# A change to a kernel

A Trainium2 kernel in raw Bass. Each change is traced through the code before it is run; then its result is given, and at the end why.

## The inputs

From the reference program:

~~~python
D_MODEL = 1024
BATCH = 1
SEQ = 1024
DEPTH = 2
DEC_BATCH = 8
DEC_SEQ = 16
PAST_LEN = 128
CHUNK = 64
N_MIXERS = 2
N_A = (DEPTH + 1) // 2
N_B = DEPTH // 2
H_A = 4
DK = D_MODEL // (2 * H_A)
DV = D_MODEL // H_A
QK_W = H_A * DK
V_W = H_A * DV
A_PROJ = 2 * QK_W + 2 * V_W + 2 * H_A
GATE_CAP = 15.0
F_BIAS = 3.0
MLP_CHUNK = 128
G_B = 4
MLP_INNER = 2 * D_MODEL
DG = MLP_INNER // G_B
D_FF = -(-8 * D_MODEL // (3 * 256)) * 256
EPS = 1e-6
kernel_name = 'hybrid_mlstm_chunkmlp_stream_step'
_drawn_inputs = setup_inputs
def setup_inputs(seed: int = 0) -> dict:
    key = jax.random.key(seed)
    ks = jax.random.split(key, 24)
    f32 = jnp.float32
    nrm = lambda k, s, sc: jax.random.normal(k, s, f32) * sc
    a_b_gate = jnp.concatenate([
        nrm(ks[8], (N_A, H_A), 0.1),
        F_BIAS + nrm(ks[9], (N_A, H_A), 0.5)], axis=-1)
    return {
        'x_prompt': nrm(ks[0], (BATCH, SEQ, D_MODEL), 1.0),
        'x_sample': nrm(ks[1], (DEC_BATCH, DEC_SEQ, D_MODEL), 1.0),
        'state_C': nrm(ks[2], (DEC_BATCH, N_A, H_A, DV, DK), 0.1),
        'state_n': nrm(ks[3], (DEC_BATCH, N_A, H_A, DK), 0.5),
        'state_m': nrm(ks[4], (DEC_BATCH, N_A, H_A), 0.5),
        'g_mix': 1.0 + nrm(ks[5], (DEPTH, D_MODEL), 0.02),
        'g_ffn': 1.0 + nrm(ks[6], (DEPTH, D_MODEL), 0.02),
        'g_final': 1.0 + nrm(ks[7], (D_MODEL,), 0.02),
        'a_w_in': nrm(ks[10], (N_A, D_MODEL, A_PROJ), D_MODEL ** -0.5),
        'a_b_gate': a_b_gate,
        'a_g_out': 1.0 + nrm(ks[11], (N_A, V_W), 0.02),
        'a_w_out': nrm(ks[12], (N_A, V_W, D_MODEL), V_W ** -0.5),
        'b_w_in': nrm(ks[13], (N_B, D_MODEL, 2 * MLP_INNER), D_MODEL ** -0.5),
        'b_g_v': 1.0 + nrm(ks[14], (N_B, MLP_INNER), 0.02),
        'b_w_s': nrm(ks[15], (N_B, G_B, MLP_CHUNK, MLP_CHUNK), MLP_CHUNK ** -0.5),
        'b_b_s': 1.0 + nrm(ks[16], (N_B, G_B, MLP_CHUNK), 0.02),
        'b_w_out': nrm(ks[17], (N_B, MLP_INNER, D_MODEL), MLP_INNER ** -0.5),
        'f_w_gu': nrm(ks[18], (DEPTH, D_MODEL, 2 * D_FF), D_MODEL ** -0.5),
        'f_w_down': nrm(ks[19], (DEPTH, D_FF, D_MODEL), D_FF ** -0.5),
    }
def setup_inputs(seed=0):
    import zlib
    import numpy as np
    out = dict(_drawn_inputs(seed))
    spreads = {}
    factors = {'g_ffn': 2.974, 'g_final': 2.865, 'a_g_out': 4.658, 'b_g_v': 2.786, 'b_b_s': 5.418}
    for name, (base, spread) in spreads.items():
        noise = np.random.default_rng([zlib.crc32(name.encode()), seed]).standard_normal(out[name].shape)
        drawn = base * np.exp(spread * noise) if base else spread * noise
        out[name] = __import__('jax').numpy.asarray(drawn.astype(out[name].dtype))
    for name, factor in factors.items():
        out[name] = (out[name] * factor).astype(out[name].dtype)
    return out
~~~

## The kernel

This version passes the check below. Parts that the changes do not touch are left out, as marked.

~~~python
from contextlib import ExitStack
import concourse.bass as bass
import concourse.mybir as mybir
from concourse.alu_op_type import AluOpType as ALU
ACT = mybir.ActivationFunctionType
F32 = mybir.dt.float32
F32R = mybir.dt.float32r
P = 128
D = 1024
KD = D // P
SEQ = 1024
DEC_B, DEC_S = 8, 16
NT = (SEQ + DEC_B * DEC_S) // P
NP = SEQ // P
TOK = NT * P
NG = 3
TG = TOK // NG
TPG = NT // NG
H, DK, DV = 4, 128, 256
QK_W, V_W = H * DK, H * DV
A_PROJ = 2 * QK_W + 2 * V_W + 2 * H
CAP = 15.0
# ... lines 23 to 27 left out
EPS = 1e-6
# ... lines 29 to 32 left out
Q_A, Q_M, Q_WI, Q_EMT, Q_WS, Q_DECAY, NQ = 0, 1, 2, 3, 4, 5, 6
# ... lines 34 to 39 left out
    def count(self, i, u, add=0):
# ... lines 41 to 93 left out
def u_pieces(i):
    return (U_PIECES_LAST, U_FREES_LAST) if type(i) is int and i == NF // 4 - 1 else (U_PIECES, U_FREES)
def splits_after(n):
    done = sum(v for k, v in SPLITS_AFTER.items() if k < n)
    return P_ORDER[done:done + SPLITS_AFTER.get(n, 0)]
LAST_K = KD - 1
PLAIN_NORMS = [0, 2]
def hi_done(n, g, k):
    return KD * NG * PLAIN_NORMS.index(n) + BY_GROUP.index((g, k)) + 1
def lo_done(n, g, k):
# ... lines 104 to 111 stand in the diff
def taken(t):
    mine = TICKETS[t] in BY_ACT
    return sum((x in BY_ACT) == mine for x in TICKETS[:t + 1])
NTICK = len(TICKETS)
N_ACT = sum(x in BY_ACT for x in TICKETS)
N_DVE = NTICK - N_ACT
def build(nc, x_prompt, x_sample, state_C, state_n, state_m, g_mix, g_ffn, g_final,
# ... lines 119 to 122 left out
    with ctx:
        def sb(name, shape, dt=F32, stack=ctx):
            return stack.enter_context(nc.sbuf_tensor(name, shape, dt))
        def sem(name):
            return ctx.enter_context(nc.semaphore(name))
# ... lines 128 to 131 left out
        ident = sb("ident", [P, P])
        ones = sb("ones", [P, P])
        gains = sb("gains", [P, G_ALL])
        r_tok = gains[:, 0:NT]
        tri = sb("tri", [P, P])
        tri_s = sb("tri_s", [P, P])
        eps_t = sb("eps_t", [P, 1])
# ... lines 139 to 176 left out
        with ExitStack() as part:
# ... lines 178 to 180 left out
            qT = pa("qT", [P, TOK])
            v_tok = pa("v_tok", [P, NT, DV + 1])
            sig_o = pa("sig_o", [P, 2, TOK])
            dmat = pa("dmat", [P, NT, P])
            qw = pa("qw", [P, TOK])
# ... lines 186 to 191 left out
            num = pa("num", [P, NT, DV + 1])
            c_nat = pa("c_nat", [P, 2, DEC_B, DK])
            with ExitStack() as sub:
                state = sb("state", [P, NT, DV + 1], F32, sub)
                c_smp = sb("c_smp", [P, DEC_B, DV + 1], F32, sub)
            with ExitStack() as sub:
                h_hi = sb("h_hi", [P, 2, TOK], F32R, sub)
            hold_h = pa("hold_h", [P, (NT + DEC_B) * (DV + 1)])
            pack = pa("pack", [P, H, NQ, NT])
            cur = pa("cur", [P, NQ, NT])
# ... lines 202 to 204 left out
            b_mem = pa("b_mem", [P, DEC_B])
            n_nat = pa("n_nat", [DEC_B, DK])
            g_bias = pa("g_bias", [2 * H, 1])
            g_h = pa("g_h", [P, 2])
            nstat = pa("nstat", [P, 6, NT])
# ... lines 210 to 217 stand in the diff
        q_blk = kT[:, 0:DEC_B * P].rearrange("p (b t) -> p b t", b=DEC_B)
        h_tail = hold_h[:, (NT + DEC_B) * (DV + 1) - 4 * P:(NT + DEC_B) * (DV + 1)]
        blk, blk_last, last = (h_tail[:, k * P:(k + 1) * P] for k in range(3))
        reset = h_tail[0:H * NT, 3 * P:4 * P]
        small = num_flat[:, 0:8 * H * NT].rearrange("p (q h c) -> p q h c", q=8, h=H)
        gtok = num_flat[:, 8 * H * NT:8 * H * NT + NT * 2 * H].rearrange("p (c g) -> p c g", c=NT)
        gT = qT
        aT = qw
        h_f = dmat[:, :, :].rearrange("p c t -> p (c t)")
        with ExitStack() as part:
            vs = sb("vs", [P, NT, NF, P], F32, part)
        with ExitStack() as part:
# ... lines 230 to 242 left out
            with ExitStack() as sub:
                rstd_b = sb("rstd_b", [P, TOK], F32, sub)
        t_tail = t_b[:, :, :].rearrange("p a t -> p (a t)")[:, G_B * P:2 * TG]
        first_block = t_tail[:, 0:G_B * DEC_S].rearrange("p (g s) -> p g s", g=G_B)
        mv = t_tail[:, 64:64 + 2 * NT].rearrange("p (c s) -> p c s", c=NT)
# ... lines 248 to 253 stand in the diff
            return ps[b % 8][:, 0:n]
        const_ok = sem("const_ok")
        x_loaded = [sem(f"x_loaded{g}") for g in range(NG)]
        rows_loaded = sem("rows_loaded")
        small_loaded = sem("small_loaded")
# ... lines 259 to 277 left out
        dve_step = sem("dve_step")
        act_step = sem("act_step")
        pool_step = sem("pool_step")
        gt_mm, gt_act, gt_scaled, gt_tr, gate_pe, gate_dve, gate_act = (
            sem(x) for x in ("gt_mm", "gt_act", "gt_scaled", "gt_tr", "gate_pe", "gate_dve", "gate_act"))
# ... lines 283 to 290 stand in the diff
        stored = sem("stored")
        g_scaled = [sem(f"g_scaled{x}") for x in range(2)]
        s_scaled = [sem(f"s_scaled{x}") for x in range(2)]
        g_silu = [sem(f"g_silu{x}") for x in range(2)]
        h_full = [sem(f"h_full{x}") for x in range(2)]
# ... lines 296 to 314 left out
        def tok(t, g):
            return t[..., g * TG:(g + 1) * TG]
        def tiles(ap):
            return ap.rearrange("p (c t) -> p c t", c=TPG)
# ... lines 319 to 332 left out
        def _(sp):
            def load(phase, i, u, src, width=P):
# ... lines 335 to 341 left out
                sp.dma_start(dst, src).then_inc(raw_loaded[r], 16)
            a_in = a_w_in[0].rearrange("(k p) n -> p k n", p=P)
            for g in range(NG):
                for c in range(TPG * g, TPG * g + TPG):
                    src = x_prompt[0, c * P:(c + 1) * P, :] if c < NP else x_sample.rearrange("b s d -> (b s) d")
                    sp.dma_start(x_in[:, c, :], src).then_inc(x_loaded[g], 16)
                if g == 0:
                    for at, src, n in ((G_MIX, g_mix.rearrange("l (k p) -> (l k) p", p=P), 2 * KD),
# ... lines 350 to 353 left out
                        sp.dma_start(gain_rows[at:at + n, :], src).then_inc(rows_loaded, 16)
                    sp.wait_ge(raw_clear, 1)
                    load(W_GATES, 0, 0, a_in[:, :, A_PROJ - 2 * H:A_PROJ], 2 * H)
            sp.dma_start(m_in[:, :], state_m[:, 0, :].unsqueeze(1).to_broadcast([DEC_B, DEC_S, H]))\
# ... lines 358 to 362 left out
            n_in = state_n[:, 0].rearrange("b h d -> h b d")
            n_to = n_sample[:, 0].rearrange("b h d -> h b d")
            def head(h):
                def load_vo(u):
                    at = 2 * QK_W + (u % 2) * P + (V_W if u >= 4 else 0)
# ... lines 368 to 377 stand in the diff
                    sp.wait_ge(c_stored, h * (16 * 5) + 1)
                for j in range(2):
                    sp.dma_start(c_nat[:, j, :, :], c_in[bass.ds(h, 1), j].rearrange("o v b d -> (o v) b d"))\
                        .then_inc(c_loaded, 16)
                sp.dma_start(n_nat[:, :], n_in[bass.ds(h, 1)].rearrange("o b d -> (o b) d")).then_inc(n_loaded, 16)
                load_vo(4)
                load_vo(5)
                for u in range(6, 8):
                    load(W_HEADS, h, u, a_out[bass.ds(h * 2 + (u - 6), 1)].rearrange("o p n -> (o p) n"))
                sp.wait_ge(t_act, h * N_ACT + taken(ticket("cfin")))
                sp.dma_start(C_prompt[0, 0].rearrange("h (j v) d -> h v j d", j=2)[bass.ds(h, 1)]
                             .rearrange("o v j d -> (o v) j d"), c_out[:, 0:2, :]).then_inc(c_stored, 16)
                sp.dma_start(n_prompt[0, 0].rearrange("h (d o) -> h d o", o=1)[bass.ds(h, 1)]
                             .rearrange("a d o -> (a d) o"), c_out[:, 2, 0:1]).then_inc(c_stored, 16)
                sp.wait_ge(t_dve, h * N_DVE + taken(ticket("un")))
# ... lines 393 to 395 left out
                sp.dma_start(n_to[bass.ds(h, 1)].rearrange("o b d -> (o b) d"), n_nat[:, :]).then_inc(c_stored, 16)
# ... lines 397 to 399 left out
            def ffn(layer, before):
# ... lines 401 to 405 left out
                def load_down(i, c):
                    sp.dma_start(w_raw[c][:, :, :].rearrange("p k n -> p (k n)"),
                                 down[bass.ds(step(i, 2, c), 1)].rearrange("o p n -> (o p) n")).then_inc(f_loaded[c], 16)
# ... lines 409 to 470 left out
            sp.dma_start(rstd_b[:, :], rstd_kept.to_broadcast([P, TOK])).then_inc(b_rstd_back, 16)
# ... lines 472 to 487 left out
        def _(pool):
# ... lines 489 to 531 left out
            def split_unit(phase, i, u, slot_free=None):
# ... lines 533 to 542 left out
                nc.gpsimd.tensor_tensor(w_lo[s][:, :, :], w_raw[r][:, :, :], w_hi[s][:, :, :].bitcast(F32),
                                        ALU.subtract).then_inc(split, 1)
# ... lines 545 to 548 left out
            def ffn(layer):
                def lower(i, pos, src):
                    pool.wait_ge(left_hi, prepared(layer, i, pos))
                    nc.gpsimd.tensor_tensor(left(layer, w_lo, pos), src, left(layer, w_hi, pos).bitcast(F32),
                                            ALU.subtract).then_inc(left_lo, 1)
# ... lines 554 to 604 left out
        def _(pe):
# ... lines 606 to 631 left out
            def row_sums(n, b=6):
                for c in range(NT):
                    pe.wait_ge(summed, NG * n + c // TPG + 1)
# ... lines 635 to 638 left out
            for c in range(NT):
# ... lines 640 to 643 left out
                if c % TPG == 0:
                    pe.wait_ge(x_loaded[c // TPG], 16 * TPG)
# ... lines 646 to 670 left out
            def gates_sums():
                pe.wait_ge(gate_dve, 1)
# ... lines 673 to 675 left out
                ins.then_inc(gate_pe, 1)
            def gates_max():
                pe.wait_ge(gate_dve, 2)
                pe.transpose(ps[6][0:H * NT, 0:P], small[:, 2, :, :].rearrange("p h c -> p (h c)"), ident[:, :])\
                    .then_inc(gate_pe, 1)
                pe.wait_ge(gate_dve, 3)
                pe.transpose(ps[6][:, P:P + H * NT], aT[0:H * NT, P:2 * P], ident[0:H * NT, 0:H * NT])\
                    .then_inc(gate_pe, 1)
            def gates_last():
                pe.wait_ge(gate_dve, 4)
                for c0, c1, m in ((0, NP, last), (NP, NT, blk_last)):
                    ins = pe.matmul(by_head(6, 2 * P)[:, :, c0:c1], m[:, :], cm[:, :, c0:c1], start=True, stop=True)
                ins.then_inc(gate_pe, 1)
            def gates_decay():
                pe.wait_ge(gate_dve, 5)
# ... lines 691 to 696 stand in the diff
                    sum_all(0, 0, 4)
                elif n == 1:
                    sum_all(0, 1, 4)
                    sum_all(0, 2, 4)
                elif n == 2:
                    pe.wait_ge(r_ready, NG)
# ... lines 703 to 710 left out
            def head(h):
                first = type(h) is int
                def turn(n):
                    if n < 3:
                        pe.wait_ge(a_evac, h * 6 + 3 + n + 1)
                        src = tok(kT[:, :], n)
                    else:
                        pe.wait_ge(a_vtmp, h * 6 + (n - 3) + 1)
                        src = v_tmp[:, (n % 2) * TG:(n % 2 + 1) * TG]
# ... lines 720 to 746 left out
                def wait_bank(t):
                    if t >= 8:
                        if TICKETS[t - 8] in BY_ACT:
                            pe.wait_ge(t_act, h * N_ACT + taken(t - 8))
                        else:
                            pe.wait_ge(t_dve, h * N_DVE + taken(t - 8))
                    elif t < 3:
                        pe.wait_ge(a_sig, h * 3 + t + 1)
                    elif t < 6:
# ... lines 756 to 768 stand in the diff
                    for c in range(g * TPG, (g + 1) * TPG):
                        ins = pe.matmul(bank(t)[:, (c % TPG) * P:(c % TPG + 1) * P], kT[:, c * P:(c + 1) * P],
                                        qT[:, c * P:(c + 1) * P], start=True, stop=True)
                    ins.then_inc(t_pe, 1)
                pe.wait_ge(c_loaded, h * 32 + 32)
                pe.wait_ge(n_loaded, h * 16 + 16)
                wait_bank(ticket("nt"))
                for k in range(4):
                    t = ticket("ctr", k)
                    wait_bank(t)
                    for b in range(2):
                        for j in range(2):
                            ins = pe.transpose(ps[t % 8][:, (2 * b + j) * P:(2 * b + j + 1) * P],
                                               c_nat[:, j, 2 * k + b, :], ident[:, :])
                    ins.then_inc(t_pe, 1)
                t = ticket("nt")
                pe.transpose(ps[t % 8][:, 0:DEC_B], n_nat[:, :], ident[0:DEC_B, 0:DEC_B]).then_inc(t_pe, 1)
                for c in range(NP):
                    t = ticket("u", c)
                    wait_bank(t)
                    pe.matmul(bank(t, DV + 1), k_tok[:, c, :], v_tok[:, c, :], start=True, stop=True)\
                        .then_inc(t_pe, 1)
                pe.wait_ge(a_kb, h + 1)
                for j in range(2):
                    for half in range(2):
                        t = ticket("us", 2 * j + half)
                        wait_bank(t)
                        pe.matmul(ps[t % 8][:, :], v_tok[:, NP, j * P:(j + 1) * P],
                                  k_blk[:, 4 * half:4 * half + 4, :], start=True, stop=True).then_inc(t_pe, 1)
                t = ticket("un")
                wait_bank(t)
                pe.matmul(ps[t % 8][0:DEC_B, 0:DK], b_mem[:, :], k_tok[:, NP, :], start=True, stop=True)\
                    .then_inc(t_pe, 1)
                t = ticket("cfin")
                wait_bank(t)
                pe.wait_ge(t_dve, h * N_DVE + taken(ticket("u", NP - 1)))
                for j in range(2):
                    ins = pe.transpose(ps[t % 8][:, j * P:(j + 1) * P], state[:, NP, j * P:(j + 1) * P], ident[:, :])
                ins.then_inc(t_pe, 1)
                for c in range(NT):
                    t = ticket("pv", c)
                    wait_bank(t)
                    if c == NP:
                        pe.wait_ge(a_qblk, h + 1)
                    pe.matmul(bank(t, DV + 1), dmat[:, c, :], v_tok[:, c, :], start=True, stop=False)
                    if c < NP:
                        ins = pe.matmul(bank(t, DV + 1), qw[:, c * P:(c + 1) * P], state[:, c, :],
                                        start=False, stop=True)
                    else:
                        for b in range(DEC_B):
                            ins = pe.matmul(bank(t, DV + 1), q_blk[:, b, :], c_smp[:, b, :],
                                            start=False, stop=(b == DEC_B - 1))
                    ins.then_inc(t_pe, 1)
                pe.wait_ge(split, W_HEADS.count(h, 5, 1))
                def o_piece(g):
                    t = ticket("o", g)
# ... lines 825 to 831 stand in the diff
                        for c in range(TPG):
                            ins = pe.transpose(bank(t)[:, c * P:(c + 1) * P],
                                               num[:, g * TPG + c, j * P:(j + 1) * P], ident[:, :])
                        ins.then_inc(t_pe, 1)
# ... lines 836 to 843 stand in the diff
                    pe.wait_ge(a_hlo, h * 6 + 2 * g + 2)
                    for j in range(KD):
                        n = KD * g + j
                        if n < 6:
                            wait_bank(max(t for t in range(NTICK) if t % 8 == n) + 8)
                        else:
                            pe.wait_ge(wd_add, h * 24 + n + 1)
                        for a in range(2):
                            ins = passes(bank(n % 6), W_HEADS.slots[6 + a], [j], lambda k: tok(h_hi[:, a, :], g),
                                         lambda k: tok(h_lo[:, a, :], g), a == 0, a == 1,
# ... lines 854 to 858 left out
            def ffn(layer, n, bank_free):
# ... lines 860 to 879 left out
                def sum_first(g):
                    pe.wait_ge(summed, NG * n + g + 1)
                    pe.matmul(bank(7 - g), ones[:, :], tok(rstd_f[:, :], g), start=True, stop=True).then_inc(r_sum, 1)
# ... lines 883 to 1042 left out
            for c in range(NT):
                for half in range(2):
# ... lines 1045 to 1050 left out
                    pe.wait_ge(n_full, KD * (c // TPG + 1))
# ... lines 1052 to 1056 left out
        def _(act):
            def norm(n, gain, added, dst, squares_free=None, b=7):
# ... lines 1059 to 1061 left out
                for g, k in BY_GROUP:
                    added(g, k)
                    out, says = (xn_hi, n_hi) if n < 4 else (x_gain, n_full)
                    act.activation(tok(out[:, k, :], g), tok(xT[:, k, :], g), ACT.Copy,
                                   scale=gains[:, gain + k:gain + k + 1]).then_inc(says, 1)
# ... lines 1067 to 1083 left out
            def turned(g, k):
                if k == 0:
# ... lines 1086 to 1093 left out
                    act.wait_ge(xt_dve, TPG * (g + 1))
                    act.wait_ge(xt_act, TPG * (g + 1))
            norm(0, G_MIX, turned, rstd_a, lambda: act.wait_ge(xt_pe, 2 * NT), 4)
            for g in range(NG):
                act.wait_ge(gt_rms, g + 1)
                if g == 0:
                    act.wait_ge(small_loaded, 32)
                    act.activation(g_bias[:, :], g_bias[:, :], ACT.Copy, scale=1.0 / CAP).then_inc(act_step, 1)
                    act.wait_ge(act_step, 1)
                act.activation(tok(gT[0:2 * H, :], g), bank(GATE_BANKS[g])[0:2 * H, :], ACT.Tanh, bias=g_bias[:, :],
                               scale=1.0 / CAP).then_inc(gt_act, 1)
            act.wait_ge(gt_scaled, 2)
            act.activation(small[:, 1, :, :], small[:, 1, :, :], ACT.Exp, scale=-1.0).then_inc(act_step, 1)
            act.wait_ge(act_step, 2)
# ... lines 1108 to 1114 stand in the diff
                    act.wait_ge(a_tr, h * 9 + 3 + n + 1)
                    g, j = n % 3, n // 3
                    act.activation(v_tok[:, g * TPG:(g + 1) * TPG, j * P:(j + 1) * P], tiles(bank(6 + (3 + n) % 2)),
                                   ACT.Copy).then_inc(a_vtok, 1)
# ... lines 1119 to 1127 stand in the diff
                    act.wait_ge(t_pe, h * NTICK + t + 1)
                    act.activation(c_smp[:, 2 * k:2 * k + 2, 0:DV],
                                   ps[t % 8][:, :].rearrange("p (b v) -> p b v", b=2), ACT.Copy).then_inc(t_act, 1)
                t = ticket("nt")
                act.wait_ge(t_pe, h * NTICK + t + 1)
                act.activation(c_smp[:, :, DV], ps[t % 8][:, 0:DEC_B], ACT.Copy).then_inc(t_act, 1)
                t = ticket("cfin")
                act.wait_ge(t_dve, h * N_DVE + taken(ticket("u", NP - 1)))
                act.wait_ge(c_stored, h * 80 + 1)
                act.activation(c_out[:, 2, 0:1], state[:, NP, DV:DV + 1], ACT.Copy).then_inc(act_step, 1)
                act.wait_ge(t_pe, h * NTICK + t + 1)
                act.activation(c_out[:, 0:2, :], ps[t % 8][:, 0:DV].rearrange("p (j v) -> p j v", j=2), ACT.Copy)\
                    .then_inc(t_act, 1)
                for c in range(NT):
                    act.wait_ge(t_dve, h * N_DVE + taken(ticket("pv", c)))
# ... lines 1143 to 1152 stand in the diff
                    act.activation(tok(sig_o[:, 1, :], g), bank(t), ACT.Sigmoid).then_inc(t_act, 1)
            def ffn(layer, n, gain, added, free):
                def round_left(i, pos, src, *slot_free):
                    act.wait_ge(*slot_free)
                    act.activation(left(layer, w_hi, pos), src, ACT.Copy).then_inc(left_hi, 1)
                def round_first(pos, *slot_free):
# ... lines 1159 to 1161 left out
                def block_hi(q):
                    for k in range(KD):
                        added(LAST_GROUP[q], k)
                        act.activation(xs_hi[:, q // 2, block_of(k // KH, q), k % KH, :], quart(xT[:, k, :], q),
                                       ACT.Copy, scale=gains[:, gain + k:gain + k + 1]).then_inc(x_his, 1)
                def squares(g):
                    act.activation(sq_ffn[g], tok(xT[:, :, :], g), ACT.Square).then_inc(squared, 1)
# ... lines 1169 to 1205 left out
                def keep_p1(i, kind):
                    for s in range(2):
# ... lines 1208 to 1211 left out
                        act.activation(piece_of(hg_hi32, s, 0), bank(4 * s, QT), ACT.Copy).then_inc(p1_kept, 1)
# ... lines 1213 to 1256 left out
                for s in range(2):
                    act.wait_ge(x_diff, 2 * layer + s + 1)
                    for k in range(KH):
                        t1 = xs_lo32[:, s, X_T1, k, :]
                        act.activation(t1, t1, ACT.Copy, scale=gains[:, gain + k:gain + k + 1]).then_inc(x_t1, 1)
# ... lines 1262 to 1293 left out
            act.activation(rs_v[:, :, 0], mv[:, :, 1], ACT.Sqrt, bias=eps_t[:, :]).then_inc(ln_root, 1)
# ... lines 1295 to 1337 left out
            for c in range(NT):
                act.wait_ge(yt_pe, 2 * c + 2)
                act.activation(y_out[:, c, D // 2:D], ps[(2 * c + 1) % 8][:, :], ACT.Copy,
                               scale=r_tok[:, c:c + 1]).then_inc(yt_act, 1)
        @block.vector
        def _(dve):
# ... lines 1344 to 1349 left out
            def add_up(n, g):
# ... lines 1351 to 1355 left out
                dve.tensor_tensor(tok(ss[:, :], g), sq[:, 0, :], sq[:, 1, :], ALU.add).then_inc(summed, 1)
            def lower(n, gain, g, k):
                dve.wait_ge(n_hi, hi_done(n, g, k))
                dve.scalar_tensor_tensor(tok(xn_lo[:, k, :], g), tok(xT[:, k, :], g), gains[:, gain + k:gain + k + 1],
                                         tok(xn_hi[:, k, :], g).bitcast(F32), ALU.mult, ALU.subtract).then_inc(n_lo, 1)
            def invert(n, dst):
                for g in range(NG):
                    add_up(n, g)
                for g in range(NG):
                    dve.wait_ge(r_root, NG * n + g + 1)
                    dve.reciprocal(tok(dst[:, :], g), tok(dst[:, :], g)).then_inc(r_ready, 1)
                dve.wait_ge(r_ready, NG * (n + 1))
            def block_lo(layer, gain, q, k):
                at = (slice(None), q // 2, block_of(k // KH, q), k % KH, slice(None))
                dve.wait_ge(x_his, 40 * layer + KD * q + k + 1)
                dve.scalar_tensor_tensor(xs_lo[at], quart(xT[:, k, :], q), gains[:, gain + k:gain + k + 1],
                                         xs_hi[at].bitcast(F32), ALU.mult, ALU.subtract).then_inc(x_los, 1)
            def turned(g):
                for c in range(g * TPG, (g + 1) * TPG):
                    dve.wait_ge(xt_pe, 2 * c + 1)
                    dve.tensor_copy(xT[:, 0:4, c * P:(c + 1) * P],
                                    ps[(2 * c) % 8][:, :].rearrange("p (k t) -> p k t", k=4)).then_inc(xt_dve, 1)
                if g == 0:
                    dve.wait_ge(gains_turned, 1)
                    dve.tensor_copy(gains[:, :], ps[6][:, 0:G_ALL]).then_inc(gains_ready, 1)
                    dve.wait_ge(gains_ready, 1)
                dve.wait_ge(xt_dve, TPG * (g + 1))
# ... lines 1383 to 1388 left out
            dve.drain().then_inc(a_fac, 1)
# ... lines 1390 to 1396 left out
            for g in range(NG):
                piece = bank(GATE_BANKS[g])[0:2 * H, :]
                dve.wait_ge(gt_mm, g + 1)
                dve.tensor_tensor(piece, piece, tok(rstd_a[0:2 * H, :], g), ALU.mult).then_inc(gt_rms, 1)
# ... lines 1401 to 1408 left out
            dve.wait_ge(gate_act, 1)
            link(dve.tensor_scalar(lf, fg, 0.0, None, ALU.min))
            dve.tensor_tensor(lf, lf, tmp, ALU.subtract).then_inc(gate_dve, 1)
            dve.wait_ge(gate_pe, 1)
            link(dve.tensor_copy(bt, ps[7][:, 0:H * NT].rearrange("p (h c) -> p h c", h=H)))
            dve.tensor_tensor(a, ig, bt, ALU.subtract).then_inc(gate_dve, 1)
            dve.wait_ge(gate_pe, 2)
            link(dve.tensor_copy(aT[0:H * NT, 0:P], ps[6][0:H * NT, 0:P]))
            dve.tensor_tensor_scan(aT[0:H * NT, P:2 * P], reset[:, :], aT[0:H * NT, 0:P], -BIG, ALU.min, ALU.max)\
                .then_inc(gate_dve, 1)
            dve.wait_ge(gate_pe, 3)
            dve.tensor_copy(cm, ps[6][:, P:P + H * NT].rearrange("p (h c) -> p h c", h=H)).then_inc(gate_dve, 1)
            dve.wait_ge(gate_pe, 4)
# ... lines 1422 to 1436 left out
            dve.tensor_tensor(pack[:, :, Q_WI, :], mp, pack[:, :, Q_M, :], ALU.subtract)
            link(dve.tensor_tensor(mt, bt, pack[:, :, Q_M, :], ALU.add))
            dve.tensor_scalar(pack[:, :, Q_EMT, :], mt, -1.0, None, ALU.mult)
            dve.tensor_tensor(pack[:, :, Q_WS, :], a, ml, ALU.subtract)
            dve.tensor_tensor(pack[:, :, Q_DECAY, :], mp, ml, ALU.subtract).then_inc(gt_scaled, 1)
            dve.wait_ge(gate_act, 2)
            dve.tensor_tensor(dmat[:, 0, 0:H * DEC_B].rearrange("p (h b) -> p h b", h=H),
                              b_first[:, :].unsqueeze(1).to_broadcast([P, H, DEC_B]),
                              pack[:, :, Q_DECAY, NP].unsqueeze(2).to_broadcast([P, H, DEC_B]), ALU.mult)\
                .then_inc(gate_dve, 1)
            dve.wait_ge(gate_pe, 5)
            dve.tensor_copy(dec_s[:, :, :].rearrange("p h b -> p (h b)"), ps[6][:, 0:H * DEC_B])
            dve.tensor_copy(dec8[0:DEC_B, :], ps[6][0:DEC_B, P:P + H])
            dve.tensor_scalar(tri[:, :], tri[:, :], -BIG, BIG, ALU.mult, ALU.add)
# ... lines 1451 to 1457 stand in the diff
                step = 0
                def hlink(ins):
                    nonlocal step
                    step += 1
                    ins.then_inc(dve_step, 1)
                    dve.wait_ge(dve_step, h * HEAD_STEPS + (base + step))
                hlink(dve.tensor_copy(cur[:, :, :].rearrange("p q c -> p (q c)"),
                                      pack[:, :, :, :].rearrange("p h q c -> p (h q c)")
                                      [:, bass.ds(h * (NQ * NT), NQ * NT)]))
                dve.tensor_copy(g_h[:, :], gains[:, bass.ds(h * 2 + G_OUT, 2)])
                dve.tensor_copy(nstat[:, 4, 0:DEC_B],
                                dec_s[:, :, :].rearrange("p h b -> p (h b)")[:, bass.ds(h * DEC_B, DEC_B)])
                hlink(dve.tensor_copy(nstat[0:DEC_B, 5, 0:1], dec8[0:DEC_B, bass.ds(h, 1)]))
                def q(k):
                    return cur[:, k, :].unsqueeze(2)
# ... lines 1473 to 1478 left out
                def k_evac(g):
                    dve.wait_ge(a_mm, h * 15 + 3 + g + 1)
                    times_rms(tok(kT[:, :], g), 3 + g, g).then_inc(a_evac, 1)
# ... lines 1482 to 1486 left out
                def weigh_k(g):
                    dve.wait_ge(a_tr, h * 9 + g + 1)
                    dve.tensor_tensor(k_tok[:, g * TPG:(g + 1) * TPG, :], tiles(bank(6 + g % 2)),
                                      q(Q_WS)[:, g * TPG:(g + 1) * TPG, :].to_broadcast([P, TPG, P]), ALU.mult)\
# ... lines 1491 to 1498 left out
                k_evac(2)
                weigh_k(1)
                v_evac(0)
                weigh_k(2)
                for n in range(1, 6):
# ... lines 1504 to 1540 stand in the diff
                for c in range(NP):
                    t = ticket("u", c)
                    dve.wait_ge(t_pe, h * NTICK + t + 1)
                    dve.scalar_tensor_tensor(state[:, c + 1, :], state[:, c, :], cur[:, Q_DECAY, c:c + 1],
                                             bank(t, DV + 1), ALU.mult, ALU.add).then_inc(t_dve, 1)
                    dve.wait_ge(t_dve, h * N_DVE + taken(t))
                for j in range(2):
                    for half in range(2):
                        t = ticket("us", 2 * j + half)
                        bs = slice(4 * half, 4 * half + 4)
                        dve.wait_ge(t_pe, h * NTICK + t + 1)
                        hlink(dve.tensor_tensor(c_nat[:, j, bs, :], c_nat[:, j, bs, :],
                                                nstat[:, 4, bs].unsqueeze(2).to_broadcast([P, 4, DK]), ALU.mult))
                        dve.tensor_tensor(c_nat[:, j, bs, :], c_nat[:, j, bs, :],
                                          ps[t % 8][:, :].rearrange("p (b d) -> p b d", b=4), ALU.add)\
                            .then_inc(t_dve, 1)
                t = ticket("un")
                dve.wait_ge(t_pe, h * NTICK + t + 1)
                dve.scalar_tensor_tensor(n_nat[:, :], n_nat[:, :], nstat[0:DEC_B, 5, 0:1], ps[t % 8][0:DEC_B, 0:DK],
                                         ALU.mult, ALU.add).then_inc(t_dve, 1)
                hlink(dve.memset(q_blk[:, :, :], 0.0))
                for b in range(DEC_B):
                    sl = slice(b * DEC_S, (b + 1) * DEC_S)
                    ins = dve.tensor_copy(q_blk[:, b, sl], qw[:, NP * P + b * DEC_S:NP * P + (b + 1) * DEC_S])
                ins.then_inc(a_qblk, 1)
                for c in range(NT):
                    t = ticket("pv", c)
                    dve.wait_ge(t_pe, h * NTICK + t + 1)
                    dve.tensor_copy(num[:, c, :], bank(t, DV + 1)).then_inc(t_dve, 1)
                dve.wait_ge(t_dve, h * N_DVE + taken(ticket("pv", NT - 1)))
                ssq, r, t2, std = (nstat[:, k, :] for k in range(4))
# ... lines 1572 to 1587 stand in the diff
                    times_rms(bank(t), t, g).then_inc(a_oscaled, 1)
# ... lines 1589 to 1595 stand in the diff
                        buf = h_f[:, j * TG:(j + 1) * TG]
                        dve.wait_ge(t_pe, h * NTICK + t + 1)
                        if j == 1:
                            dve.wait_ge(t_act, h * N_ACT + taken(ticket("o", g)))
                        dve.scalar_tensor_tensor(buf, bank(t), g_h[:, j:j + 1], tok(sig_o[:, j, :], g),
                                                 ALU.mult, ALU.mult).then_inc(t_dve, 1)
                        dve.wait_ge(t_dve, h * N_DVE + taken(t))
                        hlink(dve.tensor_copy(tok(h_hi[:, j, :], g), buf))
                        dve.tensor_tensor(tok(h_lo[:, j, :], g), buf, tok(h_hi[:, j, :], g).bitcast(F32),
                                          ALU.subtract).then_inc(a_hlo, 1)
                for n in range(24):
                    g, j = n // KD, n % KD
                    dve.wait_ge(wd_mm, h * 24 + n + 1)
                    dve.tensor_tensor(tok(xT[:, j, :], g), tok(xT[:, j, :], g), bank(n % 6), ALU.add)\
# ... lines 1610 to 1617 left out
            def ffn(layer, n, gain):
# ... lines 1619 to 1628 left out
                for g in range(NG):
                    dve.wait_ge(r_root, NG * n + g + 1)
                    dve.reciprocal(tok(rstd_f[:, :], g), tok(rstd_f[:, :], g)).then_inc(r_ready, 1)
# ... lines 1632 to 1644 left out
                def hidden_lo(i, at, s, o):
                    dve.wait_ge(h_his[layer], step(i, 8, at + 1))
                    dve.tensor_tensor(piece_of(hg_lo, s, o), piece_of(hidden32, s, o),
                                      piece_of(hg_hi, s, o).bitcast(F32), ALU.subtract).then_inc(h_los[layer], 1)
# ... lines 1649 to 1655 left out
                def sum_lo(s, x, his):
                    dve.wait_ge(x_his, 40 * layer + 32 + his)
                    dve.tensor_tensor(xs_lo[:, s, x, :, :], right(s, x), xs_hi[:, s, x, :, :].bitcast(F32),
                                      ALU.subtract).then_inc(x_los, 1)
# ... lines 1660 to 1669 left out
                for s in range(2):
                    dve.tensor_tensor(right(s, X_T1), quart(xT[:, 0:KH, :], 2 * s + 1), quart(xT[:, 0:KH, :], 2 * s),
                                      ALU.subtract).then_inc(x_diff, 1)
# ... lines 1673 to 1703 left out
                def body(i):
                    before_mixer = layer == 0 and type(i) is int
                    for kind in range(2):
# ... lines 1707 to 1739 left out
                        for s in range(2):
                            for n_, (j, o) in enumerate(((P2, 0), (P3, 2), (P4, 3))):
                                at = 2 + 3 * s + n_
                                dve.wait_ge(prod_mm[j], product(layer, i, kind, s))
                                dve.tensor_tensor(bank(4 * s + o, QT), bank(4 * s + o, QT), piece_of(hg_hi32, s, o),
                                                  ALU.add).then_inc(u_added, 1)
# ... lines 1746 to 1801 left out
            def scale_u(i, n):
                g = u_pieces(i)[0][n][1]
                dve.wait_ge(bu_mm, i * 12 + n + 1)
                dve.tensor_tensor(bank(n % 6), bank(n % 6), tok(rstd_b[:, :], g), ALU.mult).then_inc(bu_scaled, 1)
# ... lines 1806 to 1821 left out
            for c in range(NT):
# ... lines 1823 to 1827 left out
                for q in range(0, 4, 2):
                    t = 4 * c + q
                    dve.wait_ge(mx_mm, t + 1)
                    dve.tensor_copy(vs[:, c, FPG * q:FPG * (q + 1), :],
                                    ps[6 + t % 2][:, :].rearrange("p (f t) -> p f t", f=FPG)).then_inc(mx_dve, 1)
# ... lines 1833 to 1835 left out
            def gate_u(i, n):
# ... lines 1837 to 1856 left out
                dve.tensor_tensor(piece, tiles(buf), tiles(bank(n % 6)), ALU.mult).then_inc(bu_gate, 1)
# ... lines 1858 to 1865 left out
            for n in range(12):
                gate_u(NF // 4 - 1, n)
                for g, f in splits_after(n):
                    dve.wait_ge(ps_hi, P_ORDER.index((g, f)) + 1)
                    dve.tensor_tensor(p_lo[:, g * TPG:(g + 1) * TPG, f, :], vs[:, g * TPG:(g + 1) * TPG, f, :],
                                      tiles(tok(p_hi[:, f, :], g)).bitcast(F32), ALU.subtract).then_inc(ps_lo, 1)
            def project(i, n):
# ... lines 1873 to 1875 left out
                dve.tensor_tensor(out, out, bank(n), ALU.add).then_inc(bo_add, 1)
# ... lines 1877 to 1889 left out
            dve.reciprocal(r_tok[:, :], r_tok[:, :]).then_inc(y_done, 1)
# ... lines 1891 to 1915 left out
~~~

## The check

Each version is built for the chip and then run in the instruction-level simulator with its race detector on. The run must end, and the outputs must be finite and agree with the reference within bounds. A version can fail by a data race, a semaphore race, a deadlock, NaN or inf, wrong values, a read of memory that it has not written, or a refusal by the build. The simulator fills memory that was never written with NaN and refuses most reads of bytes that still belong to an earlier tile.

## Change 1, to the kernel above

~~~diff
--- before.py
+++ after.py
@@ -104,8 +104,8 @@
     return hi_done(n, g, k)
 LN_DVE = [NP, 0, 2, 4, 6]
 LN_ACT = [1, 3, 5, 7]
-TICKETS = (["mb"] * 3 + ["wib"] * 3 + ["s"] * 3 + ["ctr"] * 4 + ["nt"] + ["u"] * NP + ["us"] * 4 + ["un", "cfin"]
-           + ["pv"] * NT + ["o"] * 2 + ["ht"] * 2 + ["o"] + ["ht"] * 4)
+TICKETS = (["s"] * 3 + ["ctr"] * 4 + ["nt"] + ["u"] * NP + ["us"] * 4 + ["un", "cfin"]
+           + ["pv"] * NT + ["o"] * 2 + ["ht"] * 4 + ["o"] + ["ht"] * 2)
 BY_ACT = {"ctr", "nt", "cfin", "o"}
 def ticket(name, k=0):
     return [t for t, x in enumerate(TICKETS) if x == name][k]
@@ -210,8 +210,7 @@
             m_out = pa("m_out", [P, 2, H])
             m_in = pa("m_in", [P, H])
         num_flat = num[:, :, :].rearrange("p c v -> p (c v)")
-        diag = num_flat[:, 0:NT * P].rearrange("p (c t) -> p c t", c=NT)
-        diag2 = qw[:, :].rearrange("p (c t) -> p c t", c=NT)
+        m_row = num_flat[:, 0:NT * P]
         k_blk = num_flat[:, NT * P:NT * P + DEC_B * DK].rearrange("p (b d) -> p b d", b=DEC_B)
         c_out = qT[:, 0:3 * P].rearrange("p (j v) -> p j v", j=3)
         v_tmp = dmat[:, :, :].rearrange("p c t -> p (c t)")
@@ -248,6 +247,7 @@
         rs_v = t_tail[:, 96:96 + 3 * NT].rearrange("p (c s) -> p c s", c=NT)
         RQ = INNER // 4
         row_buf = [w_s_in[:, :, :].rearrange("p g s -> p (g s)"), t_b[:, :, :].rearrange("p a t -> p (a t)")[:, 0:RQ]]
+        row_kept = nc.dram_tensor("row_kept", [H, NQ, TOK], F32, kind="Internal").ap()
         rstd_kept = nc.dram_tensor("rstd_kept", [1, TOK], F32, kind="Internal").ap()
         ps = [ctx.enter_context(nc.psum_tensor(f"ps{b}", [P, 512], F32)) for b in range(8)]
         def bank(b, n=TG):
@@ -283,8 +283,8 @@
         a_mm, a_evac, a_vtmp, a_sig = sem("a_mm"), sem("a_evac"), sem("a_vtmp"), sem("a_sig")
         a_tr, a_ktok, a_vtok = sem("a_tr"), sem("a_ktok"), sem("a_vtok")
         t_pe, t_act, t_dve = sem("t_pe"), sem("t_act"), sem("t_dve")
-        a_diag, a_dargs, a_exp, a_qblk, a_kb = (
-            sem(x) for x in ("a_diag", "a_dargs", "a_exp", "a_qblk", "a_kb"))
+        a_dargs, a_exp, a_qblk, a_kb = (sem(x) for x in ("a_dargs", "a_exp", "a_qblk", "a_kb"))
+        rows_kept, m_back, wi_back, den_sq = sem("rows_kept"), sem("m_back"), sem("wi_back"), sem("den_sq")
         a_ssq, a_fac, a_hlo, a_sqrt = sem("a_ssq"), sem("a_fac"), sem("a_hlo"), sem("a_sqrt")
         wd_mm, wd_add = sem("wd_mm"), sem("wd_add")
         c_loaded, n_loaded, c_stored = sem("c_loaded"), sem("n_loaded"), sem("c_stored")
@@ -368,10 +368,22 @@
                     load(W_HEADS, h, u, a_in[:, :, bass.ds(h * DV + at, P)])
                 for u, col in enumerate((h * DK, h * DK + QK_W)):
                     load(W_HEADS, h, u, a_in[:, :, bass.ds(col, P)])
+                if type(h) is int:
+                    sp.wait_ge(gate_act, 3)
+                    for k in range(2):
+                        sp.dma_start(row_kept[2 * k:2 * k + 2].rearrange("h q (c p) -> (h q c) p", p=P),
+                                     aT[0:2 * NQ * NT, k * P:(k + 1) * P])\
+                            .then_inc(rows_kept, 16)
                 load_vo(2)
+                if type(h) is int:
+                    sp.wait_ge(rows_kept, 32)
+                    sp.wait_ge(gate_dve, 6)
+                else:
+                    sp.wait_ge(t_pe, h * NTICK)
+                sp.dma_start(m_row, row_kept[bass.ds(h, 1), Q_M, :].to_broadcast([P, TOK])).then_inc(m_back, 16)
+                sp.dma_start(qw[:, :], row_kept[bass.ds(h, 1), Q_WI, :].to_broadcast([P, TOK])).then_inc(wi_back, 16)
                 load_vo(3)
                 if type(h) is int:
-                    sp.wait_ge(gate_dve, 6)
                     sp.dma_start(m_prompt[0], m_out[0:1, 0, :]).then_inc(stored, 16)
                     sp.dma_start(m_sample[:, 0, :], m_out[0:P:DEC_S, 1, :]).then_inc(stored, 16)
                 else:
@@ -691,6 +703,11 @@
                 pe.matmul(ps[6][:, 0:H * DEC_B], ones[:, :], dmat[:, 0, 0:H * DEC_B], start=True, stop=True)
                 pe.matmul(ps[6][0:DEC_B, P:P + H], b_first[:, :], pack[:, :, Q_DECAY, NP], start=True, stop=True)\
                     .then_inc(gate_pe, 1)
+                rows = pack[:, :, :, :].rearrange("p h q c -> p (h q c)")
+                n = 2 * NQ * NT
+                for k in range(2):
+                    ins = pe.transpose(ps[6][0:n, (2 + k) * P:(3 + k) * P], rows[:, k * n:(k + 1) * n], ident[:, :])
+                ins.then_inc(gate_pe, 1)
                 pe.wait_ge(gate_dve, 6)
             def between(n):
                 if n == 0:
@@ -756,13 +773,6 @@
                         pe.wait_ge(a_vtmp, h * 6 + t + 1)
                     else:
                         pe.wait_ge(a_vtok, h * 6 + 6)
-                for name, src in (("mb", diag), ("wib", diag2)):
-                    pe.wait_ge(a_diag, h * 2 + (1 if name == "mb" else 2))
-                    for g in range(NG):
-                        t = ticket(name, g)
-                        wait_bank(t)
-                        pe.matmul(bank(t), ones[:, :], src[:, g * TPG:(g + 1) * TPG, :], start=True, stop=True)\
-                            .then_inc(t_pe, 1)
                 for g in range(NG):
                     t = ticket("s", g)
                     wait_bank(t)
@@ -825,7 +835,7 @@
                     wait_bank(t)
                     unit_piece(W_HEADS, 5, g, t).then_inc(t_pe, 1)
                 def output_turn(g):
-                    pe.wait_ge(a_fac, h + 2)
+                    pe.wait_ge(a_fac, h * 3 + (g + 2))
                     for j in range(2):
                         t = ticket("ht", 2 * g + j)
                         wait_bank(t)
@@ -836,8 +846,8 @@
                 o_piece(0)
                 o_piece(1)
                 output_turn(0)
+                output_turn(1)
                 o_piece(2)
-                output_turn(1)
                 output_turn(2)
                 pe.wait_ge(split, W_HEADS.count(h, 7, 1))
                 for g in range(NG):
@@ -1108,7 +1118,8 @@
             act.activation(small[:, 1, :, :], small[:, 1, :, :], ACT.Ln, bias=ones[:, 0:1]).then_inc(gate_act, 1)
             act.wait_ge(gt_scaled, 3)
             act.activation(pack[:, :, Q_WI:NQ, :], pack[:, :, Q_WI:NQ, :], ACT.Exp).then_inc(gate_act, 1)
-            act.wait_ge(gate_act, 2)
+            act.wait_ge(gate_pe, 6)
+            act.activation(aT[0:2 * NQ * NT, 0:2 * P], ps[6][0:2 * NQ * NT, 2 * P:4 * P], ACT.Copy).then_inc(gate_act, 1)
             act.drain().then_inc(c_stored, 1)
             with act.Fori(0, H) as h:
                 for n in range(6):
@@ -1119,9 +1130,10 @@
                 for g in range(NG):
                     act.wait_ge(a_oscaled, h * 6 + g + 1)
                     act.activation(tok(sig_o[:, 0, :], g), bank(g), ACT.Sigmoid).then_inc(a_sig, 1)
-                for g in range(NG):
-                    act.wait_ge(a_dargs, h * 3 + g + 1)
-                    act.activation(dmat[:, g * TPG:(g + 1) * TPG, :], dmat[:, g * TPG:(g + 1) * TPG, :], ACT.Exp)\
+                for c in range(NT):
+                    if c == 0 or c == NP:
+                        act.wait_ge(a_dargs, h * 2 + (1 if c < NP else 2))
+                    act.activation(dmat[:, c, :], dmat[:, c, :], ACT.Exp, bias=cur[:, Q_A, c:c + 1], scale=-1.0)\
                         .then_inc(a_exp, 1)
                 for k in range(4):
                     t = ticket("ctr", k)
@@ -1143,10 +1155,11 @@
                     act.activation(v_tok[:, c, 0:DV], num[:, c, 0:DV], ACT.Square, accum_out=nstat[:, 0, c:c + 1])\
                         .then_inc(a_ssq, 1)
                 act.wait_ge(a_qblk, h + 1)
-                act.wait_ge(a_fac, h + 1)
-                act.wait_ge(a_sqrt, h * 2 + 1)
-                act.activation(nstat[:, 3, :], nstat[:, 2, :], ACT.Sqrt, bias=eps_t[:, :], scale=1.0 / DV)\
-                    .then_inc(a_sqrt, 1)
+                act.wait_ge(a_fac, h * 3 + 1)
+                act.wait_ge(a_sqrt, h * 3 + 1)
+                act.activation(nstat[:, 1, :], nstat[:, 1, :], ACT.Square, scale=EPS ** 0.5).then_inc(den_sq, 1)
+                act.wait_ge(a_sqrt, h * 3 + 2)
+                act.activation(nstat[:, 3, :], nstat[:, 2, :], ACT.Sqrt).then_inc(a_sqrt, 1)
                 for g in range(NG):
                     t = ticket("o", g)
                     act.wait_ge(a_oscaled, h * 6 + 3 + g + 1)
@@ -1451,7 +1464,7 @@
             dve.tensor_scalar(tri_s[:, :], tri_s[:, :], -BIG, BIG, ALU.mult, ALU.add)
             dve.memset(v_tok[:, :, DV:DV + 1], 1.0).then_inc(gate_dve, 1)
             dve.wait_ge(gate_dve, 6)
-            HEAD_STEPS = 21
+            HEAD_STEPS = 18
             base = n_link
             def head(h):
                 last_head = type(h) is int
@@ -1504,37 +1517,21 @@
                     v_evac(n)
                 dve.tensor_tensor(k_blk, k_tok[:, NP, :].unsqueeze(1).to_broadcast([P, DEC_B, DK]),
                                   b_mem[:, :].unsqueeze(2).to_broadcast([P, DEC_B, DK]), ALU.mult).then_inc(a_kb, 1)
-                eye = ident[:, :].unsqueeze(1).to_broadcast([P, NT, P])
-                dve.tensor_tensor(diag, eye, q(Q_M).to_broadcast([P, NT, P]), ALU.mult).then_inc(a_diag, 1)
-                dve.tensor_tensor(diag2, eye, q(Q_WI).to_broadcast([P, NT, P]), ALU.mult).then_inc(a_diag, 1)
                 for g in range(NG):
                     dve.wait_ge(a_mm, h * 15 + 12 + g + 1)
                     times_rms(bank(g), g, g).then_inc(a_oscaled, 1)
                 dve.wait_ge(a_tr, h * 9 + 9)
-                for g in range(NG):
-                    t = ticket("mb", g)
-                    dve.wait_ge(t_pe, h * NTICK + t + 1)
-                    part = dmat[:, g * TPG:(g + 1) * TPG, :]
-                    if g < NG - 1:
-                        ins = dve.tensor_tensor(part, tri[:, :].unsqueeze(1).to_broadcast([P, TPG, P]), tiles(bank(t)),
-                                                ALU.add)
-                    else:
-                        dve.tensor_tensor(part[:, 0:2, :], tri[:, :].unsqueeze(1).to_broadcast([P, 2, P]),
-                                          tiles(bank(t))[:, 0:2, :], ALU.add)
-                        ins = dve.tensor_tensor(part[:, 2, :], tri_s[:, :], tiles(bank(t))[:, 2, :], ALU.add)
-                    ins.then_inc(t_dve, 1)
-                    dve.wait_ge(t_dve, h * N_DVE + taken(t))
-                    dve.tensor_tensor(part, q(Q_A)[:, g * TPG:(g + 1) * TPG, :].to_broadcast([P, TPG, P]), part,
-                                      ALU.subtract).then_inc(a_dargs, 1)
-                for g in range(NG):
-                    t = ticket("wib", g)
-                    dve.wait_ge(t_pe, h * NTICK + ticket("wib", NG - 1) + 1)
-                    dve.tensor_tensor(tok(qw[:, :], g), tok(qT[:, :], g), bank(t), ALU.mult).then_inc(t_dve, 1)
-                dve.wait_ge(t_dve, h * N_DVE + taken(ticket("wib", NG - 1)))
+                dve.wait_ge(m_back, h * 16 + 16)
+                rows = m_row.rearrange("p (c t) -> p c t", c=NT)
+                dve.tensor_tensor(dmat[:, 0:NP, :], rows[:, 0:NP, :], tri[:, :].unsqueeze(1).to_broadcast([P, NP, P]),
+                                  ALU.add).then_inc(a_dargs, 1)
+                dve.tensor_tensor(dmat[:, NP, :], rows[:, NP, :], tri_s[:, :], ALU.add).then_inc(a_dargs, 1)
+                dve.wait_ge(wi_back, h * 16 + 16)
+                hlink(dve.tensor_tensor(qw[:, :], qT[:, :], qw[:, :], ALU.mult))
                 for g in range(NG):
                     t = ticket("s", g)
                     dve.wait_ge(t_pe, h * NTICK + t + 1)
-                    dve.wait_ge(a_exp, h * 3 + g + 1)
+                    dve.wait_ge(a_exp, h * NT + TPG * (g + 1))
                     part = dmat[:, g * TPG:(g + 1) * TPG, :]
                     dve.tensor_tensor(part, part, tiles(bank(t)), ALU.mult).then_inc(t_dve, 1)
                 hlink(dve.memset(state[:, 0, :], 0.0))
@@ -1572,16 +1569,16 @@
                 den = num[:, :, DV]
                 hlink(dve.tensor_scalar(r, den, -1.0, None, ALU.mult))
                 hlink(dve.tensor_tensor(r, r, den, ALU.max))
-                hlink(dve.tensor_tensor(r, r, cur[:, Q_EMT, :], ALU.max))
-                hlink(dve.reciprocal(r, r))
+                dve.tensor_tensor(r, r, cur[:, Q_EMT, :], ALU.max).then_inc(a_sqrt, 1)
                 dve.wait_ge(a_ssq, h * NT + NT)
-                hlink(dve.tensor_tensor(t2, ssq, r, ALU.mult))
-                dve.tensor_tensor(t2, t2, r, ALU.mult).then_inc(a_sqrt, 1)
-                dve.wait_ge(a_sqrt, h * 2 + 2)
+                dve.wait_ge(den_sq, h + 1)
+                dve.scalar_tensor_tensor(t2, ssq, 1.0 / DV, r, ALU.mult, ALU.add).then_inc(a_sqrt, 1)
+                dve.wait_ge(a_sqrt, h * 3 + 3)
                 hlink(dve.reciprocal(std, std))
-                hlink(dve.tensor_tensor(r, r, std, ALU.mult))
-                dve.tensor_tensor(num[:, :, 0:DV], num[:, :, 0:DV], r.unsqueeze(2).to_broadcast([P, NT, DV]), ALU.mult)\
-                    .then_inc(a_fac, 1)
+                for g in range(NG):
+                    part = num[:, g * TPG:(g + 1) * TPG, 0:DV]
+                    dve.tensor_tensor(part, part, std.unsqueeze(2)[:, g * TPG:(g + 1) * TPG, :]
+                                      .to_broadcast([P, TPG, DV]), ALU.mult).then_inc(a_fac, 1)
                 def scale_o(g):
                     t = ticket("o", g)
                     dve.wait_ge(t_pe, h * NTICK + t + 1)
@@ -1589,7 +1586,7 @@
                 scale_o(0)
                 scale_o(1)
                 for g in range(NG):
-                    if g == 1:
+                    if g == 2:
                         scale_o(2)
                     for j in range(2):
                         t = ticket("ht", 2 * g + j)
~~~

### Trace

1. Hunks in order.
- `TICKETS`: `mb` and `wib` go (43 to 37 tickets); the tail becomes o,o,ht×4,o,ht×2; banks `t % 8` shift.
- `diag`, `diag2` go; `m_row` is `num_flat[:, 0:1152]`.
- New DRAM `row_kept` [4,6,1152]; semaphores `rows_kept`, `m_back`, `wi_back`, `den_sq`; `a_diag` goes.
- SP: stores `aT` to `row_kept`, broadcasts rows into `m_row` and `qw`; the `gate_dve` wait moves up.
- PE: two transposes of `pack` into `ps[6]` columns 256..511; mb/wib matmuls go; `a_fac` wait `h*3+g+2`; `o_piece(2)` moves.
- ACT: copy `ps[6]` to `aT`; Exp per tile with bias; new Square; `a_fac`, `a_sqrt` counts.
- DVE: `HEAD_STEPS` 18; `dmat` from `m_row`; `qw` product; new normaliser; `scale_o(2)` at g==2.

2. Tickets: s 0-2, ctr 3-6, nt 7, u 8-15, us 16-19, un 20, cfin 21, pv 22-30, o 31,32, ht 33-36, o 37, ht 38,39. The sum is 3+4+1+8+4+2+9+2+4+1+2 = 40, so the 37 and 43 of step 1 are wrong: the old list has 46 and the new one 40. `N_ACT` = 9, `N_DVE` = 31. PE, DVE and ACT all take tickets in list order: DVE runs scale_o 0,1, ht 33-36, scale_o(2), ht 38,39. In `wait_bank`, s waits `a_sig`, tickets 3-5 wait `a_vtmp` h*6+4..6 and 6-7 wait `a_vtok` h*6+6; these guard banks by number and still fit. o(2) at 37 uses bank 5 and waits on pv 29, which DVE has already passed.

3. `HEAD_STEPS`: one `hlink` is added (`qw`). Four are removed: the EMT max, `reciprocal(r, r)`, `t2 = ssq*r`, `r*std`. 21+1−4 = 18, which matches.

4. Shapes. n = 2·6·9 = 108 ≤ 128. `rows[:, k*108:(k+1)*108]` is [128,108] and transposes to [108,128] in the order (h q c). That matches `row_kept[2k:2k+2]` as "(h q c) p", so token c·128+p lands in place. The printed lines write all quantities except Q_A and Q_M, whose writers are in omitted lines; the old code read both per head through `cur`.

5. PSUM bank 6 in `gates_decay`. The second matmul gives `gate_pe` = 5. The new transposes follow on PE with no wait and write `ps[6][0:108, 256:512]`; only the last increments `gate_pe` to 6. On DVE:
`dve.wait_ge(gate_pe, 5)`
`dve.tensor_copy(dec_s..., ps[6][:, 0:H * DEC_B])`
`dve.tensor_copy(dec8[0:DEC_B, :], ps[6][0:DEC_B, P:P + H])`
Does anything keep these reads apart from the transposes? The DVE wait stays at 5. It is met when the second matmul completes, and the transposes are then next in the PE stream. `pe.wait_ge(gate_dve, 6)` comes after the transposes, so PE does not wait for DVE first. The transposes write partitions 0..107, all four quadrants. `dec_s` reads 128 partitions, `dec8` reads quadrant 0. The columns are disjoint: 0..31 and 128..131 against 256..511. The Trainium skill, PSUM — Partial Sum Buffer, states that two engines on one bank and quadrant at once collide, even at disjoint columns, and that guards must go by bank. So a PE write and a DVE read of bank 6 are unordered on every schedule.

6. The ACT copy on the same bank. `act.wait_ge(gate_pe, 6)` orders it after the transposes, but not after the DVE copies. DVE's `gate_dve` = 6 comes on the memset after them, and ACT does not wait for it. The same page counts read against read as a collision, so this is a second conflict on bank 6. In the other direction, PE's wait at the end of `gates_decay`, before it reuses bank 6 (the turn transposes use banks 6 and 7), is for `gate_dve` 6, not for `gate_act` 3. The waits before those turns (lines 720-746) are left out, so that third order is not settled.

7. `aT` = `qw` write by ACT. Its earlier readers are the scan (`gate_dve` 3) and PE's transpose (`gate_pe` 3), both before `gate_pe` 6. The removed `act.wait_ge(gate_act, 2)` is covered by the chain Exp → DVE `gate_dve` 5 → PE → `gate_pe` 6. SP waits `gate_act` 3 before storing. It then waits `rows_kept` 32, the full count of two DMAs, before overwriting `qw` and reading `row_kept`. Both orders hold.

8. `m_row` DMA at h=0. It overwrites `small` and `gtok`. `gate_dve` 6 follows DVE's last uses through the link chain and `gate_act` 2. At h≥1 it waits `t_pe` ≥ 40h, the last ht transpose of head h−1. That transpose waited `a_fac` (h−1)·3+4, so DVE's scaling of `num` is complete and ACT's Squares are complete through `a_ssq`. The pv matmuls that read `qw` come before it in PE order, and matmuls finish in order. DVE's `q_blk` copies from `qw` precede `a_qblk`, which PE waited on. `k_blk` starts at column 1152, clear of `m_row`. Can this wait cycle? `t_pe` = 40h needs only DMAs that SP issues before head h, so it does not.

9. `dmat` chain. `a_dargs` gets two increments per head: at h=0 waits are 1 at c=0 and 2 at c=8; at h=3 they are 7 and 8. Exp computes exp(−(m+tri)+a), which equals the old `a − (tri+m)`. `a_exp` waits are 3, 6, 9 plus 9h. The bias `cur[:, Q_A, c:c+1]` is a [128,1] SBUF operand, written by a linked copy before `a_dargs`. `num` is overwritten by the pv copies only after DVE's waits on `a_exp`, which follow the `m_row` reads. `qT` is complete through `a_evac` 6 → turn(2) → `a_tr` 9.

10. Normaliser. `a_sqrt` per head: 1 from the max, 2 from `t2`, 3 from ACT's Sqrt. At h=0 the waits are 1, 2, 3; at h=3 they are 10, 11, 12. The Square gives eps·r², and `t2 = ssq/DV + eps·r²`. Scaling by 1/sqrt(t2) equals the old (1/r)/sqrt(ssq/(r²·DV)+eps). With the gate cap, r² stays far below fp32 overflow for plausible m. `a_fac` starts at 1 from the drain and gains 3 per head. PE waits 2, 3, 4 at h=0. ACT's `h*3+1` means all of the previous head's increments. ACT's Square does not wait on DVE's `t2`, so no cycle forms.

11. Weighing. Counts, shapes and values close. The first fault met is in the gate phase before head 0: PE's new transposes write bank 6 while DVE, released at `gate_pe` 5, reads it, and nothing orders the two. The ACT read of bank 6 against the DVE reads ranks second. The main doubt is whether the detector tracks PSUM by bank or by byte, since the columns are disjoint. The check names bank conflicts among data races, so the run is expected to stop with a data race on `ps[6]`.

Verdict before the run: it fails with a data race (chance of passing: 14 in 100).

### Result

The version failed with a data race.

~~~text
PsumBankConflict: PSUM bank conflict (core 0): DVE READ(ps6) and the earlier PE WRITE(ps6) both use PSUM bank 6, partitions 0-31, and nothing orders them: the earlier instruction is PE instruction #313 and engine DVE is only synchronized with PE instructions through #311.
Prior Instruction I-1608 :  PE Matmult out=[dt.float32@ps6_set+384:[[512, 108], [1, 128]]] in=[dt.float32@ident_set:[[128, 128], [1, 128]], dt.float32@pack_set+108:[[216, 128], [1, 108]]] start_tensor_calc=True stop_tensor_calc=True is_transpose=True tile_size=(128, 128) tile_position=(0, 0)  update:S[gate_pe]++1
Current Instruction I-10305 : DVE TensorCopy wait:S[gate_pe]>=5 out=[dt.float32@dec_s_set:[[32, 128], [1, 32]]] in=[dt.float32@ps6_set:[[512, 128], [1, 32]]] 
~~~

## Trying a fix

Steps 5 and 6. PE #313 is the second transpose, `ps6_set+384`. The DVE `dec_s` copy, I-10305, needs only `gate_pe` 5, so DVE knows PE through #311. The transposes must follow `gate_dve` 6, and PE must see `gate_act` 3 before reusing bank 6.

~~~diff
--- before.py
+++ after.py
@@ -704,4 +704,5 @@
                 pe.matmul(ps[6][0:DEC_B, P:P + H], b_first[:, :], pack[:, :, Q_DECAY, NP], start=True, stop=True)\
                     .then_inc(gate_pe, 1)
+                pe.wait_ge(gate_dve, 6)
                 rows = pack[:, :, :, :].rearrange("p h q c -> p (h q c)")
                 n = 2 * NQ * NT
@@ -709,5 +710,5 @@
                     ins = pe.transpose(ps[6][0:n, (2 + k) * P:(3 + k) * P], rows[:, k * n:(k + 1) * n], ident[:, :])
                 ins.then_inc(gate_pe, 1)
-                pe.wait_ge(gate_dve, 6)
+                pe.wait_ge(gate_act, 3)
             def between(n):
                 if n == 0:
~~~

The sixth `gate_dve` increment follows both DVE copies, so the transposes, and the ACT copy behind `gate_pe` 6, come after them. DVE reaches it needing only `gate_pe` 5, and ACT reaches `gate_act` 3 from `gate_pe` 6, so neither wait closes a cycle. No count changes. The remaining risk is a later fault hidden by this one, in the row broadcasts, left-out load waits or new normaliser; the printed orders there close. Chance of passing: 83 in 100.

The patched version passed the check.

The run confirms the cure for bank 6 in the simulator; the patched version was not run on a chip. The transposes give up overlap with DVE's `tri`, `tri_s` and `v_tok` writes; a semaphore on the `dec8` copy would be a narrower place. "PE must see `gate_act` 3" rests on the left-out lines 720-746, and no run tested that hunk alone.

## Why change 1 failed

The deciding rule, from the Trainium skill, PSUM — Partial Sum Buffer, is that accesses by two engines are kept apart by bank and quadrant, not by column. Before the change, PE's next step after the second matmul was the `gate_dve` 6 wait, which protected DVE's copies. A chip is harmed whenever the accesses overlap in time: that page gives `PSUM_COLLISION`, status 1004, and mostly wrong data for the colliding reader.

The trace in hindsight. Step 5 decided it, with the right pair and cause. One false count: step 1 says "43 to 37 tickets"; the lists hold 46 and 40, as step 2 corrected. Step 11 also says that the check names bank conflicts among data races; the printed check does not name them, and only the result shows that this one was counted as a data race. The doubt in step 11 is settled for this pair: between two engines the detector judges PSUM by bank and partition range, not by byte. Step 6 left PE's reuse of the bank open on left-out waits; the patched version adds `pe.wait_ge(gate_act, 3)`, and whether it is needed was not run. Steps 4 (writers of `Q_A`, `Q_M`), 8 (link chain) and 9 (`qT` through `a_evac`) rested on left-out lines, and step 10 guessed at "plausible m"; the patched version keeps those lines and met the check in the simulator.

To carry over. When a PE instruction is added after a semaphore increment in raw Bass, list the other engines' accesses to the PSUM bank and quadrants that it writes, those released by that count or by an earlier one included, and find the wait that orders each of them against the new write; disjoint columns do not separate them.
